# A change to a kernel

A Trainium2 kernel in raw Bass. Each change is traced through the code before it is run; then its result is given, and at the end why.

## The inputs

From the reference program:

~~~python
D_MODEL = 2048
BATCH = 1
SEQ = 256
DEPTH = 1
DEC_BATCH = 8
DEC_SEQ = 1
PAST_LEN = 2048
PAGE_SIZE = 128
GLA_HEADS = 4
GLA_DK = (D_MODEL // 2) // GLA_HEADS
GLA_DV = D_MODEL // GLA_HEADS
GLA_RANK = 16
GLA_TAU = 16
GLA_CHUNK = 64
CONV_DIM = D_MODEL
CONV_WIDTH = 3
PEER_HEADS = 8
N_KEYS = 128
N_EXPERTS = N_KEYS * N_KEYS
PEER_TOPK = 16
DQ_HALF = 128
PEER_BLOCK = 128
EPS = 1e-6
W_IN_WIDTHS = (GLA_HEADS * GLA_DK, GLA_HEADS * GLA_DK, GLA_HEADS * GLA_DV, GLA_HEADS * GLA_DV,
               GLA_RANK, CONV_DIM, CONV_DIM, CONV_DIM, D_MODEL, D_MODEL)
D_IN = sum(W_IN_WIDTHS)
kernel_name = "gla_shortconv_peer_hybrid_step"
_drawn_inputs = setup_inputs
def setup_inputs(seed: int = 0) -> dict:
    key = jax.random.key(seed)
    ks = jax.random.split(key, 20)
    nrm = jax.random.normal
    f32 = jnp.float32
    return {
        "x_prompt": nrm(ks[0], (BATCH, SEQ, D_MODEL), f32),
        "x_sample": nrm(ks[1], (DEC_BATCH, DEC_SEQ, D_MODEL), f32),
        "state_gla": 0.5 * nrm(ks[2], (DEPTH, DEC_BATCH, GLA_HEADS, GLA_DK, GLA_DV), f32),
        "state_conv": nrm(ks[3], (DEPTH, DEC_BATCH, CONV_WIDTH - 1, CONV_DIM), f32),
        "norm1_g": 1.0 + 0.02 * nrm(ks[4], (DEPTH, D_MODEL), f32),
        "w_in": nrm(ks[5], (DEPTH, D_MODEL, D_IN), f32) * D_MODEL ** -0.5,
        "w_alpha_up": nrm(ks[6], (DEPTH, GLA_RANK, GLA_HEADS * GLA_DK), f32) * GLA_RANK ** -0.5,
        "b_alpha": 1.0 + 0.1 * nrm(ks[7], (DEPTH, GLA_HEADS * GLA_DK), f32),
        "gla_norm_g": 1.0 + 0.02 * nrm(ks[8], (DEPTH, GLA_HEADS * GLA_DV), f32),
        "conv_w": nrm(ks[9], (DEPTH, CONV_WIDTH, CONV_DIM), f32) * CONV_WIDTH ** -0.5,
        "conv_b": 0.02 * nrm(ks[10], (DEPTH, CONV_DIM), f32),
        "w_out": nrm(ks[11], (DEPTH, D_MODEL, D_MODEL), f32) * D_MODEL ** -0.5,
        "norm2_g": 1.0 + 0.02 * nrm(ks[12], (DEPTH, D_MODEL), f32),
        "w_query": nrm(ks[13], (DEPTH, D_MODEL, PEER_HEADS * 2 * DQ_HALF), f32) * D_MODEL ** -0.5,
        "sub_keys": nrm(ks[14], (DEPTH, 2, N_KEYS, DQ_HALF), f32) * DQ_HALF ** -0.5,
        "expert_u": nrm(ks[15], (DEPTH, N_EXPERTS, D_MODEL), f32) * D_MODEL ** -0.5,
        "expert_v": 0.1 * nrm(ks[16], (DEPTH, N_EXPERTS, D_MODEL), f32),
        "norm_f_g": 1.0 + 0.02 * nrm(ks[17], (D_MODEL,), f32),
    }
def setup_inputs(seed=0):
    import zlib
    import numpy as np
    out = dict(_drawn_inputs(seed))
    spreads = {}
    factors = {'gla_norm_g': 8.0, 'conv_b': 5.646, 'norm2_g': 8.0, 'norm_f_g': 2.823}
    for name, (base, spread) in spreads.items():
        noise = np.random.default_rng([zlib.crc32(name.encode()), seed]).standard_normal(out[name].shape)
        drawn = base * np.exp(spread * noise) if base else spread * noise
        out[name] = __import__('jax').numpy.asarray(drawn.astype(out[name].dtype))
    for name, factor in factors.items():
        out[name] = (out[name] * factor).astype(out[name].dtype)
    return out
~~~

## The kernel

This version passes the check below. Parts that the changes do not touch are left out, as marked.

~~~python
from contextlib import ExitStack
import concourse.bass as bass
from concourse import mybir
F32 = mybir.dt.float32
F32R = mybir.dt.float32r
U32 = mybir.dt.uint32
ALU = mybir.AluOpType
ACT = mybir.ActivationFunctionType
AX_X = mybir.AxisListType.X
P = 128
EPS = 1e-6
CHUNK = 128
TAU = 16.0
ONE = 1
NEG_BIG = -3.0e38
def hybrid_step(nc, x_prompt, x_sample, state_gla, state_conv, norm1_g, w_in, w_alpha_up, b_alpha,
                gla_norm_g, conv_w, conv_b, w_out, norm2_g, w_query, sub_keys, expert_u, expert_v,
                norm_f_g, y_prompt, y_sample, gla_prompt, conv_prompt, gla_sample, conv_sample):
    D = x_prompt.shape[2]
    TP, TS = x_prompt.shape[1], x_sample.shape[0]
    T = TP + TS
    KT = D // P
    H, DK, DV = state_gla.shape[2:]
    KD = DK // P
    HV = DV // P
    RANK = w_alpha_up.shape[1]
    NKEY = sub_keys.shape[2]
    PH, TOPK = 8, 16
    assert T == 2 * P + TS and KD == 2 and HV == 4 and TS * TOPK == P and NKEY == P
    COL_K = H * DK
    COL_V = 2 * H * DK
    COL_R = COL_V + H * DV
    COL_ALR = COL_R + H * DV
    COL_CB = COL_ALR + RANK
    COL_CC, COL_CX, COL_GA, COL_GB = (COL_CB + D * j for j in (1, 2, 3, 4))
    SIX = (COL_R, COL_GA, COL_CB, COL_CC, COL_CX, COL_GB)
    B_Q, B_K, B_V, B_SIX = 1, 1 + H * KD, 1 + 2 * H * KD, 1 + 2 * H * KD + KT
    SIX_PER_HEAD = 2 * 6 * 2
    B_OUT = B_SIX + H * SIX_PER_HEAD
    B_QRY = B_OUT + KT
    B_END = B_QRY + 2 * PH
    N_PAR = 5 * H + 3
    N_CONSTS, N_LATE_CONSTS = 22, 12
    N_LINKS = 17
    POSTS = 2 * 4 * 2
    def posts(n0):
        n = min(max(n0 + 1 - B_V, 0), KT)
        for b in range(min(max(n0 + 1 - B_SIX, 0), H * SIX_PER_HEAD)):
            n += (b // 2) % 6 not in (2, 3)
        return n + max(n0 + 1 - B_OUT, 0)
    B_LATE = B_QRY + 2
# ... lines 52 to 61 left out
    with ExitStack() as ctx:
        top = (nc.sbuf_base + 63) // 64 * 64
        where = [top]
        def sb_at(name, shape, dt, at):
            return nc.alloc_sbuf_tensor_at(name, shape, dt, offset=at)
        def room(nbytes):
            at = where[0]
            where[0] += (nbytes + 31) // 32 * 32
            assert where[0] <= nc.sbuf_usable_end, (where[0], nc.sbuf_usable_end)
            return at
        def size(shape):
            n = 4
            for s in shape[1:]:
                n *= s
            return n
        def sb(name, shape, dt=F32):
            return sb_at(name, shape, dt, room(size(shape)))
        def sem(name):
            return ctx.enter_context(nc.semaphore(name))
        ident = sb("ident", [P, P])
# ... lines 82 to 130 left out
        S = sb("S", [P, KD, DV])
# ... lines 132 to 153 left out
        bank = [ctx.enter_context(nc.psum_tensor(f"bank{b}", [P, 512], F32)) for b in range(8)]
# ... lines 155 to 172 left out
        pos_f = sb("pos_f", [P, 2, TOPK])
        key_sel = sb("key_sel", [P, 2, TOPK])
        soft = sb("soft", [P, TOPK])
        soft_s = sb("soft_s", [P, 1])
        soft_r = sb("soft_r", [P, 1])
        picks = sb("picks", [P, 2, TOPK])
        wide = sb("wide", [P, 2, PH, TOPK])
        own = sb("own", [P, 2, PH, TOPK])
        own_s = sb("own_s", [P, 2, PH])
        N_BLK = 2 * PH
        idx_all = sb("idx_all", [P, N_BLK * TOPK], U32)
        g_all = sb("g_all", [P, N_BLK * TOPK])
        w_all = sb("w_all", [P, N_BLK * TOPK])
        idx_s = sb("idx_s", [P, PH], U32)
        g_s = sb("g_s", [P, PH])
        w_s = sb("w_s", [P, PH])
        N_DIAG = 8
        diag = [sb(f"diag{s}", [P, P]) for s in range(N_DIAG)]
        diag_s = [sb(f"diag_s{s}", [P, TS]) for s in range(PH)]
        RING = 8
        ring_at = [room(size([P, D])) for _ in range(4)]
        ring_at += [at_raw + 2 * size([P, D]), at_w + 2 * size([P, D]), at_w + 3 * size([P, D]), at_raw + 3 * size([P, D])]
        ring = [sb_at(f"ring{s}", [P, D], F32, at) for s, at in enumerate(ring_at)]
        g_row = sb_at("g_row", [P, D], F32, ring_at[RING - 1])
        raw_lo = [sb_at(f"raw_lo{s}", [P, KT, P], F32R, at_raw + s * size([P, D])) for s in range(2)]
        where[0] = at_act
        xs_rep = sb("xs_rep", [P, D])
        y_sq = sb("y_sq", [P, D])
        gf_row = sb("gf_row", [P, D])
        assert where[0] <= at_raw
        y_tok = x2_tok
        S_U, S_V = 10, 12
        def on_pe(g, s):
            return s % 2 == 0 if g < N_BLK - 1 else s % 3 == 0 and s < 15
        ORDER = (0, 2, 1)
        def sum_bank(t):
            return 0 if t == 1 else 4
        U_, V_, US_, VS_ = "u", "v", "us", "vs"
        turn_of, done_at = {}, {}
        n_by = {"dot": 0, "dve": 0, "pe": 0}
        order_of = []
        for g in range(N_BLK + 1):
            for s in range(TOPK):
                if g < N_BLK:
                    order_of.append((U_, g, s, "dot"))
                if g > 0:
                    order_of.append((V_, g - 1, s, "pe" if on_pe(g - 1, s) else "dve"))
                if g == S_U and s % 2:
                    order_of.append((US_, 0, s // 2, "dot"))
                if g == S_V and s % 2:
                    order_of.append((VS_, 0, s // 2, "pe"))
        for n, (kind, g, s, who) in enumerate(order_of):
            n_by[who] += 1
            turn_of[kind, g, s] = n
            done_at[n] = (who, n_by[who])
        diag_free = [done_at[n][1] for n, (kind, _, _, who) in enumerate(order_of) if kind == V_ and who == "pe"]
        def ring_slot(kind, g, s):
            return turn_of[kind, g, s] % RING
        def landed(kind, g, s):
            return 16 * (turn_of[kind, g, s] // RING + 1)
        def eaten(kind, g, s):
            return done_at[turn_of[kind, g, s]][1]
        v_dram = nc.dram_tensor("v_samples", [TS, D], F32, kind="Internal").ap()
        consts = sem("consts")
        x_in = [sem(f"x_in{t}") for t in range(3)]
        par_in = sem("par_in")
        conv_in = sem("conv_in")
# ... lines 240 to 304 left out
        rep_ready = sem("rep_ready")
        ring_in = [sem(f"ring_in{s}") for s in range(RING)]
        u_used = sem("u_used")
        pe_used = sem("pe_used")
        dve_used = sem("dve_used")
        q_s_ready = sem("q_s_ready")
        wide_ready = sem("wide_ready")
# ... lines 312 to 316 left out
        ws_ready = sem("ws_ready")
        diag_ready = sem("diag_ready")
        diag_s_ready = sem("diag_s_ready")
        sum_ready = sem("sum_ready")
# ... lines 321 to 330 left out
        def m_at(k):
            return k // 4 * 2 + k % 4 // 2 * (KT // 2) + k % 2
        def kv_at(m):
            return kv_even if m % KD == 0 else v_row[m // KD % 2]
        def raw_slot(n0):
            if n0 < B_LATE:
                return n0 % 4, n0 // 4 + 1
            s = n0 % 2
            return s, (B_LATE - 1 - s) // 4 + 1 + (n0 - B_LATE) // 2 + 1
        def raw_loads(n0, i, L):
            return 16 * raw_slot(n0)[1] + i * (16 * (L // 4 if n0 < B_LATE else L // 2))
# ... lines 342 to 367 left out
            def load(n0, src, i=0, L=0):
                s = raw_slot(n0)[0]
                if n0 >= 4:
                    sp.wait_ge(lo_done, (n0 - 3 if n0 < B_LATE else n0 - 1) + i * L)
                sp.dma_start(raw[s][:], src).then_inc(raw_in[s], 16)
# ... lines 373 to 409 left out
        def _(pool):
            g = nc.gpsimd
            n = 0
            def made(ins):
                nonlocal n
                n += 1
                ins.then_inc(consts, 1)
            def ones_where(out, pattern, base, mult, first=None):
                made(g.memset(out, 0.0))
                pool.wait_ge(consts, n)
                made(g.affine_select(out=out, in_=out, compare_op=ALU.not_equal, fill=1.0, base=base,
                                     pattern=pattern, channel_multiplier=mult))
# ... lines 422 to 427 left out
            def sample_rows(m, pat, mult, width):
                made(g.memset(m[:], 1.0))
                pool.wait_ge(consts, n)
                made(g.affine_select(out=m[:], in_=m[:], compare_op=ALU.is_ge, fill=0.0, base=0,
                                     pattern=[[pat, width]], channel_multiplier=mult))
                pool.wait_ge(consts, n)
                made(g.affine_select(out=m[:], in_=m[:], compare_op=ALU.is_ge, fill=0.0, base=TOPK - 1,
                                     pattern=[[-pat, width]], channel_multiplier=-mult))
# ... lines 436 to 455 left out
            with pool.Fori(0, H) as i:
# ... lines 457 to 465 left out
                def load_v(j):
                    g.dma_start(v_row[j % 2][:], v_dram[j:j + 1, bass.ds(i * DV, DV)].partition_broadcast(P)
                                .rearrange("p o v -> p (o v)")).then_inc(v_in[j % 2], 16)
                def load(m):
                    g.dma_start(s_ring[m % 4][:], st_in[:, bass.ds(i, 1), m % KD, m // KD, :]
                                .rearrange("p o v -> p (o v)")).then_inc(s_in[m % 4], 16)
                M = KD * TS
# ... lines 473 to 509 left out
            def free_slot(n):
                if n >= RING:
                    who, count = done_at[n - RING]
                    if who == "dot":
                        pool.wait_ge(u_used, count)
                    elif who == "dve":
                        pool.wait_ge(dve_used, count)
                    else:
                        pool.wait_ge(pe_used, count)
            def fetch(table, kind, g_, s, idx):
                n = turn_of[kind, g_, s]
                free_slot(n)
                g.indirect_dma_start(ring[n % RING][:], None, table,
                                     bass.IndirectOffsetOnAxis(ap=idx, axis=0)).then_inc(ring_in[n % RING], 16)
            for b in range(N_BLK + 1):
                if b < N_BLK:
# ... lines 526 to 540 left out
        def _(act):
            a = nc.scalar
            def hi(n0, i=0, L=0):
                s = raw_slot(n0)[0]
                act.wait_ge(raw_in[s], raw_loads(n0, i, L))
                a.activation(w_hi[n0 % 2][:], raw[s][:], ACT.Copy).then_inc(hi_done, 1)
            def evac_wait(n0, i, L):
                act.wait_ge(post_done, ONE + posts(n0 - 4) + i * (POSTS if L == 24 else L if n0 >= B_V else 0))
            def norm():
                for t in range(3):
                    q = P if t < 2 else TS
                    if t:
                        act.wait_ge(ss_done, t)
                    act.wait_ge(x_in[t], 16)
                    a.activation(sq_junk[0:q, :], x_tok[0:q, t, :], ACT.Square,
                                 accum_out=ssq[0:q, t:t + 1]).then_inc(ss_done, 1)
                act.wait_ge(ms_done, 1)
                a.activation(root[:], mean_sq[:], ACT.Sqrt).then_inc(rt_done, 1)
            def act_parts(p, gcol):
                for k in range(KT):
                    act.wait_ge(tr_done, KT * p + k + 1)
                    a.activation(act_hi[:, k, :], bank[2 + k % 6][:, 0:T], ACT.Copy,
                                 scale=pcol[:, gcol + k:gcol + k + 1]).then_inc(ah_done, 1)
            act.wait_ge(chain, 1)
            norm()
            act.wait_ge(par_T, 1)
            a.activation(pcol[:], bank[2][:, 0:120], ACT.Copy).then_inc(par_ready, 1)
            act.wait_ge(par_T, 2)
            a.activation(keysT[:], bank[3][:, 0:2 * NKEY].rearrange("p (s n) -> p s n", s=2), ACT.Copy).then_inc(par_ready, 1)
            act.wait_ge(par_T, 3)
            a.activation(convT[:], bank[4][:, 0:KT * 2 * TS].rearrange("p (k r) -> p k r", k=KT), ACT.Copy).then_inc(par_ready, 1)
            hi(0)
            act.wait_ge(par_ready, 1)
# ... lines 574 to 576 left out
            hi(2)
            a.activation(alr[0:RANK, :], bank[ACC][0:RANK, 0:T], ACT.Copy).then_inc(acc_read, 1)
            def log_decay(step):
                if step == 0:
                    act.wait_ge(la_ev, H * KD)
                    a.activation(la_tmp[:], la[:], ACT.Abs).then_inc(la_step, 1)
                if step == 1:
                    act.wait_ge(la_step, 1)
                    a.activation(la_tmp[:], la_tmp[:], ACT.Exp, scale=-1.0).then_inc(la_step, 1)
                if step == 2:
                    act.wait_ge(la_step, 2)
                    a.activation(la_tmp[:], la_tmp[:], ACT.Ln, bias=1.0).then_inc(la_step, 1)
            def qkv_block(n0, i, L, out):
                act.wait_ge(mm_done, n0 + 1 + i * L)
                hi(n0 + 2, i, L)
                evac_wait(n0, i, L)
                a.activation(out, bank[ACC + n0 % 2][:, 0:T], ACT.Copy).then_inc(acc_read, 1)
            for b in range(4):
                qkv_block(B_Q + b, 0, 0, qk[:, b, :])
# ... lines 596 to 604 left out
            a.activation(cols[:, :, 6:8], cols[:, :, 4:6], ACT.Exp).then_inc(la_ready, 1)
            a.activation(decS[:], la[:, :, TP:T], ACT.Exp, scale=1.0 / TAU).then_inc(la_ready, 1)
            def chunk_exps(i, c):
                act.wait_ge(decayed, ONE + i * 2 + c)
                if c == 0:
                    act.wait_ge(staged, i * 8 + 2)
                act.wait_ge(o_mm, ONE + i * 2 + c)
                bt = la_h[:, :, c * P:(c + 1) * P]
                for k in range(KD):
                    for out, sc, col in ((dq, 1, 0), (dk, -1, 2), (dk1, -1, 4)):
                        a.activation(out[:, k, :], bt[:, k, :], ACT.Exp, scale=sc / TAU,
                                     bias=cols_h[:, k, col + c:col + c + 1]).then_inc(exps, 1)
                a.activation(dq0[:], bt, ACT.Exp, scale=1.0 / TAU).then_inc(exps, 1)
            def out_norm(i, c):
                q, src = (P, bank[OB]) if c < 2 else (TS, bank[OS])
                junk = o_sb[0:q, :]
                if c < 2:
                    act.wait_ge(o_mm, ONE + i * 2 + c + 1)
                else:
                    act.wait_ge(os_mm, ONE + i * (KD * TS) + KD * TS)
                act.wait_ge(o_tr, ONE + i * 3 + c)
                a.activation(junk, src[0:q, :], ACT.Square, accum_out=gss[0:q, c:c + 1]).then_inc(o_sum, 1)
            def out_scale(i, c):
                q, src = (P, bank[OB]) if c < 2 else (TS, bank[OS])
                act.wait_ge(o_mean, i * 3 + c + 1)
                a.activation(gss[0:q, 3:4], gss[0:q, 3:4], ACT.Sqrt).then_inc(o_root, 1)
                act.wait_ge(o_rstd, i * 3 + c + 1)
                a.activation(o_sb[0:q, :], src[0:q, :], ACT.Copy,
                             scale=gss[0:q, 4:5]).then_inc(o_ready, 1)
            def out_turned(i, c):
                act.wait_ge(o_tr, ONE + i * 3 + c + 1)
                if c == 0:
                    act.wait_ge(head_done, ONE + i)
                w = P if c < 2 else TS
                a.activation(oT[:, :, c * P:c * P + w],
                             bank[KV1 if c < 2 else OB][:, 0:HV * w].rearrange("p (b t) -> p b t", b=HV), ACT.Copy).then_inc(oT_ready, 1)
            with act.Fori(0, H) as i:
                for b in range(SIX_PER_HEAD):
# ... lines 643 to 648 left out
                    q = cg * 2 + half
                    if cg == 0 and t in (1, 2):
                        act.wait_ge(head_done, ONE + i)
                    if t == 0:
                        act.wait_ge(post_done, ONE + posts(n0 - 2) + i * POSTS)
                        a.activation(tR[half][:], src, ACT.Copy)
                        a.activation(tA[half][:], src, ACT.Sigmoid).then_inc(acc_read, 1)
                    elif t == 1:
                        a.activation(gate[:, q, :], src, ACT.Sigmoid).then_inc(acc_read, 1)
                    elif t in (2, 3, 4):
                        out = {2: yb[:, q, :], 3: tA[half][:], 4: tR[half][:]}[t]
                        a.activation(out, src, ACT.Copy).then_inc(acc_read, 1)
                    else:
                        act.wait_ge(post_done, ONE + posts(n0 - 2) + i * POSTS)
# ... lines 663 to 667 left out
                    for c in (0, 1):
                        if b == 8 * c + 4:
                            act.wait_ge(attn_mm, ONE + i * 2 + c + 1)
                            a.activation(k_tok[:], bank[MISC][:, P:3 * P].rearrange("p (k d) -> p k d", k=KD),
                                         ACT.Copy).then_inc(k_read, 1)
                    m = b - 3
                    if 0 <= m < KD * TS:
# ... lines 675 to 677 left out
                        act.wait_ge(v_in[j % 2], i * (16 * TS // 2) + 16 * (j // 2 + 1))
                        if m % KD == 0 and m:
                            act.wait_ge(s_new, ONE + i * (KD * TS) + m - 1)
                        a.activation(kv_at(m)[:], v_row[j % 2][:], ACT.Copy,
                                     scale=k_h[:, m % KD, TP + j:TP + j + 1]).then_inc(kv_ready, 1)
                    for c, at in ((0, 6), (1, 14), (2, 20)):
                        if b == at:
# ... lines 685 to 689 left out
                    if t == 5:
# ... lines 691 to 693 left out
                        a.activation(u_rows[0:2 + TS, q * P:(q + 1) * P], bank[KV1][0:2 + TS, 0:P],
                                     ACT.Copy).then_inc(u_read, 1)
                act.wait_ge(u_read, ONE + i * 4 + 4)
                ch = bass.ds(i * DV, DV)
# ... lines 698 to 702 left out
            for k in range(0, KT, 2):
                act.wait_ge(m_ready, 2 * (k // (KT // H) + 1))
                a.activation(act_hi[:, k:k + 2, :], mT[:, m_at(k):m_at(k) + 2, :], ACT.Copy).then_inc(ah_done, 2)
            with act.Fori(0, 4) as i:
                for b in range(4):
                    qkv_block(B_OUT + b, i, 4, stage[(B_OUT + b) % 2][:])
            act.wait_ge(post_done, ONE + posts(B_QRY - 1))
            def squares(nth, t):
                act.wait_ge(ss_done, nth)
                q = P if t < 2 else TS
                a.activation(x2_junk[0:q, :], x2_tok[0:q, t, :], ACT.Square,
                             accum_out=ssq[0:q, t:t + 1]).then_inc(ss_done, 1)
            squares(3, 2)
            act.wait_ge(ms_done, 2)
            a.activation(root[:, 2:3], mean_sq[:, 2:3], ACT.Sqrt).then_inc(rt_done, 1)
            act_parts(1, 80 + KT)
            squares(4, 0)
            squares(5, 1)
            act.wait_ge(ms_done, 3)
            a.activation(root[:, 0:2], mean_sq[:, 0:2], ACT.Sqrt).then_inc(rt_done, 1)
            def query_out(h):
                for half in range(2):
                    n0 = B_QRY + 2 * h + half
                    act.wait_ge(mm_done, n0 + 1)
                    src = bank[ACC + n0 % 2]
                    a.activation(q_s[:, half, h, :], src[:, TP:T], ACT.Copy).then_inc(q_s_ready, 1)
                    a.activation(stage[n0 % 2][:, 0:TP], src[:, 0:TP], ACT.Copy).then_inc(acc_read, 1)
            def query_hi(h):
                for half in range(2):
                    n0 = B_QRY + 2 * h + half
                    act.wait_ge(mm_done, n0 - 1)
                    hi(n0)
            def soft_exp(nth, rows):
                act.wait_ge(soft_in, nth + 1)
                a.activation(soft[0:rows, :], soft[0:rows, :], ACT.Exp).then_inc(soft_e, 1)
            def y_norm(t):
                q, nth = P if t < 2 else TS, ORDER.index(t)
                act.wait_ge(y_sum, 4 * nth + 4)
                if nth:
                    act.wait_ge(y_ss, nth)
                a.activation(y_sq[0:q, :], y_tok[0:q, t, :], ACT.Square,
                             accum_out=ssq[0:q, t:t + 1]).then_inc(y_ss, 1)
                act.wait_ge(y_mean, nth + 1)
                a.activation(root[0:q, t:t + 1], mean_sq[0:q, t:t + 1], ACT.Sqrt).then_inc(y_root, 1)
            n_diag = 0
            query_out(0)
            query_hi(1)
            soft_exp(0, P)
            query_out(1)
            query_hi(2)
            soft_exp(1, P)
            query_out(2)
            n_soft = 2
            for b in range(1, N_BLK + 1):
                blk = slice((b - 1) * TOPK, b * TOPK)
                act.wait_ge(u_used, eaten(U_, b - 1, TOPK - 1))
                a.activation(w_all[:, blk], w_all[:, blk], ACT.Gelu).then_inc(gelu_done, 1)
                if b == S_U + 1:
                    act.wait_ge(u_used, eaten(US_, 0, PH - 1))
                    a.activation(w_s[:], w_s[:], ACT.Gelu).then_inc(ws_gelu, 1)
                act.wait_ge(w_ready, b)
                for s in range(TOPK):
                    if not on_pe(b - 1, s):
                        continue
                    if n_diag >= N_DIAG:
                        act.wait_ge(pe_used, diag_free[n_diag - N_DIAG])
                    col = (b - 1) * TOPK + s
                    a.activation(diag[n_diag % N_DIAG][:], ident[:], ACT.Copy,
                                 scale=w_all[:, col:col + 1]).then_inc(diag_ready, 1)
                    n_diag += 1
                if b == S_U + 1:
                    act.wait_ge(ws_ready, 1)
                    for s in range(PH):
                        a.activation(diag_s[s][:], gather8[:], ACT.Copy, scale=w_s[:, s:s + 1]).then_inc(diag_s_ready, 1)
                if b + 2 < PH:
                    query_hi(b + 2)
                if b + 1 < N_BLK:
                    soft_exp(n_soft, P)
                    n_soft += 1
                if b + 2 < PH:
                    query_out(b + 2)
                if b == 6:
                    for j in range(4):
                        act.wait_ge(rep_mm, j + 1)
                        a.activation(xs_rep[:, j * 512:(j + 1) * 512], bank[j][:], ACT.Copy).then_inc(rep_ready, 1)
                if b == 7:
                    soft_exp(n_soft, PH * TS)
                    n_soft += 1
                if b == 9:
                    y_norm(0)
                if b == S_V + 1:
                    y_norm(2)
            y_norm(1)
            act.wait_ge(u_out, ONE + 32 * H)
            act.wait_ge(S_out, ONE + 16 * H)
        @block.vector
        def _(dve):
            v = nc.vector
            count = [0]
            def lo(n0, i=0, L=0):
                s = raw_slot(n0)[0]
                dve.wait_ge(hi_done, n0 + 1 + i * L)
                v.tensor_tensor(w_lo[n0 % 2][:], raw[s][:], w_hi[n0 % 2][:].bitcast(F32),
                                ALU.subtract).then_inc(lo_done, 1)
            def norm(p, src, out):
                dve.wait_ge(ss_done, 3 * p + 3)
                v.tensor_scalar(mean_sq[:], ssq[:], 1.0 / D, EPS, ALU.mult, ALU.add).then_inc(ms_done, 1)
                dve.wait_ge(rt_done, p + 1)
                v.reciprocal(rstd[:], root[:]).then_inc(rs_done, 1)
                dve.wait_ge(rs_done, p + 1)
                for t in range(3):
                    q = P if t < 2 else TS
                    v.tensor_scalar(out[0:q, t, :], src[0:q, t, :], rstd[0:q, t:t + 1], None,
                                    ALU.mult).then_inc(xn_done, 1)
            def act_parts(p, gcol):
                for k in range(KT):
                    dve.wait_ge(ah_done, (2 * p) * KT + k + 1)
                    v.scalar_tensor_tensor(out=act_lo[:, k, :], in0=bank[2 + k % 6][:, 0:T],
                                           scalar=pcol[:, gcol + k:gcol + k + 1],
                                           in1=act_hi[:, k, :].bitcast(F32),
                                           op0=ALU.mult, op1=ALU.subtract).then_inc(al_done, 1)
# ... lines 824 to 833 left out
            for m in range(H * KD):
                dve.wait_ge(la_mm, m + 1)
                v.tensor_scalar(la[:, m, :], bank[2 + m % 6][:, 0:T],
                                pcol[:, 80 + 2 * KT + m:81 + 2 * KT + m], None, ALU.add).then_inc(la_ev, 1)
            for b in range(3):
                lo(B_Q + b + 2)
# ... lines 840 to 845 left out
            for m in range(H * KD):
                if m == H * KD // 2:
                    lo(B_Q + 5)
                for c in range(2):
                    run = la[:, m, c * P:(c + 1) * P]
                    v.tensor_tensor_scan(run, attn[:], run, 0.0, ALU.mult, ALU.add).then_inc(chain, 1)
            dve.wait_ge(chain, N0 + 1 + 2 * H * KD)
            mid = la[:, :, P // 2 - 1:P // 2 + P:P]
# ... lines 854 to 862 left out
            def v_copy(n0, i, L):
                dve.wait_ge(v_tr, n0 - B_V + 1 + i * L)
                col = bass.ds((n0 - B_V) * P + i * (L * P), P) if L else slice((n0 - B_V) * P, (n0 - B_V + 1) * P)
                src = bank[MISC + n0 % 2]
                v.tensor_copy(v_tok[:, 0:2, col], src[:, 0:2 * P].rearrange("p (t c) -> p t c", t=2))
                v.tensor_copy(v_tok[0:TS, 2, col], src[0:TS, 2 * P:3 * P]).then_inc(post_done, 1)
            with dve.Fori(0, 4) as i:
                for b in range(4):
                    lo(B_V + b + 2, i, 4)
                    v_copy(B_V + b, i, 4)
            def head_step(i, b, link):
# ... lines 874 to 927 left out
                for c, at in ((0, 6), (1, 14), (2, 20)):
                    if b == at:
# ... lines 930 to 932 left out
                        v.tensor_scalar(gss[0:q_, 3:4], gss[0:q_, c:c + 1], 1.0 / DV, EPS, ALU.mult,
                                        ALU.add).then_inc(o_mean, 1)
                    if b == at + 1:
                        q_ = P if c < 2 else TS
# ... lines 937 to 945 left out
                M = KD * TS
                m = b - 3
                if 0 <= m < M:
                    dve.wait_ge(kv_ready, ONE + i * M + m + 1)
                    dve.wait_ge(s_in[m % 4], i * 64 + 16 * (m // 4) + 16)
                    v.scalar_tensor_tensor(out=s_ring[m % 4][:], in0=s_ring[m % 4][:],
                                           scalar=decS_h[:, m % KD, m // KD:m // KD + 1], in1=kv_at(m)[:],
                                           op0=ALU.mult, op1=ALU.add).then_inc(s_new, 1)
            with dve.Fori(0, H) as i:
                links = [0]
                base = N0 + 1 + 2 * H * KD
                def link(ins):
                    links[0] += 1
                    ins.then_inc(chain, 1)
                    dve.wait_ge(chain, i * N_LINKS + base + links[0])
# ... lines 961 to 965 left out
                for half in (0, 1):
                    v.tensor_tensor(mT[:, bass.ds(i * 2 + half * (KT // 2), 2), :], yb[:, 2 * half:2 * half + 2, :],
                                    gate[:, 2 * half:2 * half + 2, :], ALU.add).then_inc(m_ready, 1)
                assert links[0] == N_LINKS, links[0]
                dve.wait_ge(os_mm, ONE + i * (KD * TS) + KD * TS)
# ... lines 971 to 976 left out
            def x_add(n0, i, L):
                if n0 == B_OUT:
                    dve.wait_ge(x2_in, 32)
                dve.wait_ge(v_tr, KT + n0 - B_OUT + 1 + i * L)
                col = bass.ds((n0 - B_OUT) * P + i * (L * P), P)
                src = bank[MISC + n0 % 2]
                v.tensor_tensor(x2_tok[:, 0:2, col], src[:, 0:2 * P].rearrange("p (t c) -> p t c", t=2),
                                x2_tok[:, 0:2, col], ALU.add)
                v.tensor_tensor(x2_tok[0:TS, 2, col], src[0:TS, 2 * P:3 * P], x2_tok[0:TS, 2, col],
                                ALU.add).then_inc(post_done, 1)
            with dve.Fori(0, 4) as i:
                for b in range(4):
                    lo(B_OUT + b + 2, i, 4)
                    x_add(B_OUT + b, i, 4)
            def inverse_roots(nth, cols_):
                dve.wait_ge(ss_done, (4, 6)[nth])
                v.tensor_scalar(mean_sq[:, cols_], ssq[:, cols_], 1.0 / D, EPS, ALU.mult, ALU.add).then_inc(ms_done, 1)
                dve.wait_ge(rt_done, 2 + nth)
                v.reciprocal(rstd[:, cols_], root[:, cols_]).then_inc(rs_done, 1)
                dve.wait_ge(rs_done, 2 + nth)
# ... lines 997 to 1004 left out
            def chained(ins):
                links[0] += 1
                ins.then_inc(chain, 1)
                dve.wait_ge(chain, links[0])
            def scores(h):
                for half in range(2):
                    n0 = B_QRY + 2 * h + half
                    src = bank[MISC + n0 % 2]
                    dve.wait_ge(v_tr, 2 * KT + n0 - B_QRY + 1)
                    v.tensor_scalar(sc0[h % 2][:, half, :], src[:, 0:P], rstd[:, 0:1], None, ALU.mult)
                    v.tensor_scalar(sc1[:, h, half, :], src[:, P:2 * P], rstd[:, 1:2], None, ALU.mult).then_inc(post_done, 1)
            def query_lo(n0):
                s = raw_slot(n0)[0]
                dve.wait_ge(hi_done, n0 + 1)
                v.tensor_tensor(raw_lo[s][:], raw[s][:], w_hi[n0 % 2][:].bitcast(F32), ALU.subtract).then_inc(lo_done, 1)
            def top8(work, turn):
                eight = slice(8 * turn, 8 * turn + 8)
                for src, vals, at in work:
                    ins = v.max(vals[:, eight], src)
                chained(ins)
                for src, vals, at in work:
                    ins = v.max_index(at[:, eight], vals[:, eight], src)
                chained(ins)
                if turn == 0:
                    for src, vals, at in work:
                        ins = v.match_replace(src, vals[:, eight], src, NEG_BIG)
                    chained(ins)
            def best_keys(src, r):
                work = [(src[r, s, :], val[r, s, :], key_u[r, s, :]) for s in range(2)]
                top8(work, 0)
                top8(work, 1)
            def best_pairs(r, rows):
                chained(v.tensor_tensor(cand[r, :].rearrange("p (a b) -> p a b", a=TOPK),
                                        val[r, 0, :].unsqueeze(2).broadcast_to([rows, TOPK, TOPK]),
                                        val[r, 1, :].unsqueeze(1).broadcast_to([rows, TOPK, TOPK]), ALU.add))
                work = [(cand[r, :], best[r, :], pos[r, :])]
                top8(work, 0)
                top8(work, 1)
                v.tensor_tensor(soft[r, :], best[r, :], best[r, 0:1].broadcast_to([rows, TOPK]),
                                ALU.subtract).then_inc(soft_in, 1)
            def pick(r, rows):
# ... lines 1046 to 1060 left out
                chained(ins)
                for s in range(2):
                    ins = v.tensor_reduce(key_sel[r, s, :], hot[s][r, :, :], AX_X, ALU.add)
                chained(ins)
            def soft_norm(nth, r):
                dve.wait_ge(soft_e, nth + 1)
                chained(v.tensor_reduce(soft_s[r, :], soft[r, :], AX_X, ALU.add))
                chained(v.reciprocal(soft_r[r, :], soft_s[r, :]))
            every = slice(0, P)
            def keys_of(b):
                dve.wait_ge(post_done, ONE + posts(B_QRY + 2 * (b % PH) + 1))
                best_keys(sc0[b % 2] if b < PH else sc1[:, b - PH], every)
            def pairs_of(b):
                best_pairs(every, P)
            def experts_of(b):
                blk = slice(b * TOPK, (b + 1) * TOPK)
                pick(every, P)
                v.scalar_tensor_tensor(out=idx_all[:, blk], in0=key_sel[:, 0, :], scalar=float(NKEY),
                                       in1=key_sel[:, 1, :], op0=ALU.mult, op1=ALU.add)
                soft_norm(b if b < 9 else b + 1, every)
                v.tensor_scalar(g_all[:, blk], soft[:], soft_r[:], None, ALU.mult).then_inc(retrieved, 1)
            def dot(b, s):
                k = ring_slot(U_, b, s)
                dve.wait_ge(ring_in[k], landed(U_, b, s))
                v.tensor_tensor_reduce(ring[k][:], ring[k][:], xn_tok[:, b // PH, :], 1.0, 0.0, ALU.mult,
                                       ALU.add, w_all[:, b * TOPK + s:b * TOPK + s + 1]).then_inc(u_used, 1)
            def dot_s(s):
                k = ring_slot(US_, 0, s)
                if s == 0:
                    dve.wait_ge(rep_ready, 4)
                dve.wait_ge(ring_in[k], landed(US_, 0, s))
                v.tensor_tensor_reduce(ring[k][:], ring[k][:], xs_rep[:], 1.0, 0.0, ALU.mult, ALU.add,
                                       w_s[:, s:s + 1]).then_inc(u_used, 1)
            def weigh(b, s):
                k, t = ring_slot(V_, b, s), b // PH
                dve.wait_ge(ring_in[k], landed(V_, b, s))
                if eaten(V_, b, s) > 1:
                    dve.wait_ge(dve_used, eaten(V_, b, s) - 1)
                v.scalar_tensor_tensor(out=y_tok[:, t, :], in0=ring[k][:], scalar=w_all[:, b * TOPK + s:b * TOPK + s + 1],
                                       in1=y_tok[:, t, :], op0=ALU.mult, op1=ALU.add).then_inc(dve_used, 1)
            def weights_of(b):
                blk = slice(b * TOPK, (b + 1) * TOPK)
                dve.wait_ge(gelu_done, b + 1)
                v.tensor_tensor(w_all[:, blk], w_all[:, blk], g_all[:, blk], ALU.mult).then_inc(w_ready, 1)
                dve.wait_ge(w_ready, b + 1)
            def row_tile(t):
                q = P if t < 2 else TS
                v.scalar_tensor_tensor(out=xn_tok[0:q, t, :], in0=x2_tok[0:q, t, :], scalar=rstd[0:q, t:t + 1],
                                       in1=g_row[0:q, :], op0=ALU.mult, op1=ALU.mult).then_inc(h2_ready, 1)
            def y_add(t):
                q, nth = P if t < 2 else TS, ORDER.index(t)
                dve.wait_ge(sum_ready, nth + 1)
                if t < 2:
                    dve.wait_ge(dve_used, max(eaten(V_, t * PH + PH - 1, s) for s in range(TOPK) if not on_pe(t * PH + PH - 1, s)))
                for j in range(4):
                    part = y_tok[0:q, t, j * 512:(j + 1) * 512]
                    v.tensor_tensor(part, bank[sum_bank(t) + j][0:q, :], part, ALU.add).then_inc(y_sum, 1)
            def y_mean_of(t):
                q, nth = P if t < 2 else TS, ORDER.index(t)
                dve.wait_ge(y_ss, nth + 1)
                v.tensor_scalar(mean_sq[0:q, t:t + 1], ssq[0:q, t:t + 1], 1.0 / D, EPS, ALU.mult,
                                ALU.add).then_inc(y_mean, 1)
            def y_scale(t):
                q, nth = P if t < 2 else TS, ORDER.index(t)
                if t == 0:
                    dve.wait_ge(row_in, 32)
                dve.wait_ge(y_root, nth + 1)
                v.reciprocal(rstd[0:q, t:t + 1], root[0:q, t:t + 1]).then_inc(y_rstd, 1)
                dve.wait_ge(y_rstd, nth + 1)
                v.scalar_tensor_tensor(out=y_tok[0:q, t, :], in0=y_tok[0:q, t, :], scalar=rstd[0:q, t:t + 1],
                                       in1=gf_row[0:q, :], op0=ALU.mult, op1=ALU.mult).then_inc(y_ready, 1)
            R = PH * TS
            some = slice(0, R)
            def sample_step(s):
                if s == 9:
                    dve.wait_ge(s_scores, 1)
                    chained(v.tensor_copy(sc0[0][some], bank[0][some, 0:2 * P].rearrange("p (s c) -> p s c", s=2)))
                    best_keys(sc0[0], some)
                if s == 11:
                    best_pairs(some, R)
                if s == 13:
                    pick(some, R)
                    v.scalar_tensor_tensor(out=picks[some, 0, :], in0=key_sel[some, 0, :], scalar=float(NKEY),
                                           in1=key_sel[some, 1, :], op0=ALU.mult, op1=ALU.add)
                    soft_norm(9, some)
                    chained(v.tensor_scalar(picks[some, 1, :], soft[some, :], soft_r[some, :], None, ALU.mult))
                    for m in range(2):
                        ins = v.tensor_tensor(wide[some, m], picks[some, m, :].unsqueeze(1).broadcast_to([R, PH, TOPK]),
                                              same_h[some, :].unsqueeze(2).broadcast_to([R, PH, TOPK]), ALU.mult)
                    ins.then_inc(wide_ready, 1)
            def sample_own():
                dve.wait_ge(spread_mm, 1)
                for m in range(2):
                    ins = v.tensor_tensor(own[:, m], bank[1][:, m * P:(m + 1) * P].rearrange("p (h k) -> p h k", h=PH),
                                          own16[:].unsqueeze(1).broadcast_to([P, PH, TOPK]), ALU.mult)
                chained(ins)
                chained(v.tensor_reduce(own_s[:], own[:], AX_X, ALU.add))
                v.tensor_copy(idx_s[:], own_s[:, 0])
                v.tensor_copy(g_s[:], own_s[:, 1]).then_inc(s_picked, 1)
            scores(0)
            keys_of(0)
            pairs_of(0)
            experts_of(0)
            dve.wait_ge(row_in, 16)
            dve.wait_ge(tr_done, 2 * KT)
            row_tile(0)
            query_lo(B_QRY + 2)
            query_lo(B_QRY + 3)
            dve.wait_ge(h2_ready, 1)
            for b in range(N_BLK + 1):
                for s in range(TOPK):
                    if b < N_BLK:
                        dot(b, s)
                    if b > 0:
                        if s == 0:
                            weights_of(b - 1)
                            if b == S_U + 1:
                                dve.wait_ge(ws_gelu, 1)
                                v.tensor_tensor(w_s[:], w_s[:], g_s[:], ALU.mult).then_inc(ws_ready, 1)
                        if not on_pe(b - 1, s):
                            weigh(b - 1, s)
                    if b == S_U and s % 2:
                        dot_s(s // 2)
                    if b == 0:
                        if s in (0, 1):
                            row_tile((1, 2)[s])
                        if s == 1:
                            scores(1)
                        if s == 2:
                            dve.wait_ge(h2_ready, 3)
                            keys_of(1)
                        if s == 4:
                            pairs_of(1)
                        if s == 6:
                            experts_of(1)
                        if s in (8, 10):
                            query_lo(B_QRY + 4 + (s == 10))
                        if s == 14:
                            scores(2)
                    elif b + 1 < N_BLK:
                        if s == 1:
                            keys_of(b + 1)
                        if s == 4:
                            pairs_of(b + 1)
                        if s == 7:
                            experts_of(b + 1)
                        if b + 2 < PH:
                            if s in (2, 5):
                                query_lo(B_QRY + 2 * (b + 2) + (s == 5))
                            if s == 14:
                                scores(b + 2)
                    if b == 7 and s in (9, 11, 13):
                        sample_step(s)
                    if b == 8 and s == 9:
                        sample_own()
                    for t, at in ((0, 9), (2, S_V + 1)):
# ... lines 1217 to 1227 left out
        def _(pe):
            mm = nc.tensor.matmul
            tr = nc.tensor.transpose
            def turn(p, src):
                for k in range(KT):
# ... lines 1233 to 1235 left out
                    for t in range(3):
                        q = P if t < 2 else TS
                        if k == 0 and t in (0, 2):
                            if p == 0 or t == 2:
                                pe.wait_ge(xn_done, 3 + p)
                            else:
                                pe.wait_ge(post_done, ONE + posts(B_QRY - 1))
                        ins = tr(b[:, t * P:t * P + q], src[t][0:q, t, k * P:(k + 1) * P], ident[0:q, 0:q])
                    ins.then_inc(tr_done, 1)
            def project(n0, i=0, L=0, parts_from=None):
# ... lines 1246 to 1249 left out
                for k in range(KT):
                    hi_, lo_ = w_hi[n0 % 2][:, k, :], w_lo[n0 % 2][:, k, :]
                    if parts_from is not None and k % 2 == 0:
                        pe.wait_ge(al_done, parts_from + k + 2)
                    mm(out, hi_, act_hi[:, k, :], start=(k == 0), stop=False)
# ... lines 1255 to 1257 left out
            def to_tokens(n0, i=0, L=0):
                pe.wait_ge(acc_read, ONE + n0 + 1 + i * L)
                pe.wait_ge(post_done, ONE + posts(n0 - 2) + i * L)
                b = bank[MISC + n0 % 2]
                st = stage[n0 % 2]
                for t in range(2):
                    tr(b[:, t * P:(t + 1) * P], st[:, t * P:(t + 1) * P], ident[:])
                mm(b[0:TS, 2 * P:3 * P], st[:, TP:T], ident[:], start=True, stop=True).then_inc(v_tr, 1)
            pe.wait_ge(consts, N_CONSTS)
            pe.wait_ge(par_in, 16 * N_PAR)
            tr(bank[2][:, 0:120], prow[0:120, :], ident[0:120, 0:120]).then_inc(par_T, 1)
            pe.wait_ge(keys_in, 16)
            for s in range(2):
                ins = tr(bank[3][:, s * P:(s + 1) * P], krow[:, s, :], ident[:])
            ins.then_inc(par_T, 1)
            pe.wait_ge(conv_in, 16)
            R = 2 * TS
            for k in range(KT):
                ins = tr(bank[4][:, k * R:(k + 1) * R], crow[0:R, k * P:(k + 1) * P], ident[0:R, 0:R])
            ins.then_inc(par_T, 1)
            pe.wait_ge(par_ready, 3)
# ... lines 1279 to 1303 left out
            def head_step(i, b):
                M = KD * TS
# ... lines 1306 to 1372 left out
            def scores(n0):
                pe.wait_ge(acc_read, ONE + n0 + 1)
                pe.wait_ge(post_done, ONE + posts(n0 - 2))
                b, st, s = bank[MISC + n0 % 2], stage[n0 % 2], (n0 - B_QRY) % 2
                for t in range(2):
                    ins = mm(b[:, t * P:(t + 1) * P], st[:, t * P:(t + 1) * P], keysT[:, s, :], start=True, stop=True)
                ins.then_inc(v_tr, 1)
            def query(n0):
                pe.wait_ge(lo_done, n0 + 1)
                pe.wait_ge(acc_read, ONE + n0 - 1)
                out, lo_ = bank[ACC + n0 % 2][:, 0:T], raw_lo[raw_slot(n0)[0]]
                for k in range(KT):
                    hi_ = w_hi[n0 % 2][:, k, :]
                    mm(out, hi_, act_hi[:, k, :], start=(k == 0), stop=False)
                    mm(out, hi_, act_lo[:, k, :], start=False, stop=False)
                    ins = mm(out, lo_[:, k, :], act_hi[:, k, :], start=False, stop=(k == KT - 1))
                ins.then_inc(mm_done, 1)
            def weigh(b, s, nth, first, final):
                k, t = ring_slot(V_, b, s), b // PH
                pe.wait_ge(diag_ready, nth + 1)
                pe.wait_ge(ring_in[k], landed(V_, b, s))
                for j in range(4):
                    ins = mm(bank[sum_bank(t) + j][:], diag[nth % N_DIAG][:], ring[k][:, j * 512:(j + 1) * 512],
                             start=first, stop=final)
                ins.then_inc(pe_used, 1)
            def weigh_s(s):
                k = ring_slot(VS_, 0, s)
                if s == 0:
                    pe.wait_ge(diag_s_ready, PH)
                    pe.wait_ge(y_sum, 4)
                pe.wait_ge(ring_in[k], landed(VS_, 0, s))
                for j in range(4):
                    ins = mm(bank[sum_bank(2) + j][0:TS, :], diag_s[s][:], ring[k][:, j * 512:(j + 1) * 512],
                             start=(s == 0), stop=(s == PH - 1))
                ins.then_inc(pe_used, 1)
            for half in range(2):
                project(B_QRY + half, parts_from=None if half else 2 * KT)
# ... lines 1410 to 1416 left out
            R = PH * TS
            nth = 0
            for b in range(1, N_BLK + 1):
                for s in range(TOPK):
                    if on_pe(b - 1, s):
# ... lines 1422 to 1427 left out
                        if final:
                            pe.wait_ge(pe_used, eaten(V_, b - 1, s))
                            pe.sem_inc(sum_ready, 1)
                    if b == S_V and s % 2:
                        weigh_s(s // 2)
                        if s // 2 == PH - 1:
                            pe.wait_ge(pe_used, eaten(VS_, 0, PH - 1))
                            pe.sem_inc(sum_ready, 1)
                    if b + 2 < PH:
# ... lines 1437 to 1464 left out
_INS = ["x_prompt", "x_sample", "state_gla", "state_conv", "norm1_g", "w_in", "w_alpha_up", "b_alpha",
        "gla_norm_g", "conv_w", "conv_b", "w_out", "norm2_g", "w_query", "sub_keys", "expert_u", "expert_v",
        "norm_f_g"]
def kernel(**inputs):
# ... lines 1469 to 1473 left out
    for name in _INS:
        x = np.ascontiguousarray(inputs[name])
        arrays[f"in_{name}"] = x
        args.append(nc.dram_tensor(f"in_{name}", x.shape, mybir.dt.from_np(x.dtype), kind="ExternalInput").ap())
    xp, xs, sg, sc = (inputs[n].shape for n in _INS[:4])
    outs = [xp, xs, (sg[0], xp[0], *sg[2:]), (sc[0], xp[0], *sc[2:]), sg, sc]
    for n, shape in enumerate(outs):
        args.append(nc.dram_tensor(f"out_{n}", tuple(shape), F32, kind="ExternalOutput").ap())
# ... lines 1482 to 1485 left out
~~~

## The check

Each version is built for the chip and then run in the instruction-level simulator with its race detector on. The run must end, and the outputs must be finite and agree with the reference within bounds. A version can fail by a data race, a semaphore race, a deadlock, NaN or inf, wrong values, a read of memory that it has not written, or a refusal by the build. The simulator fills memory that was never written with NaN and refuses most reads of bytes that still belong to an earlier tile.

## Change 1, to the kernel above

~~~diff
--- before.py
+++ after.py
@@ -203,7 +203,7 @@
         y_tok = x2_tok
         S_U, S_V = 10, 12
         def on_pe(g, s):
-            return s % 2 == 0 if g < N_BLK - 1 else s % 3 == 0 and s < 15
+            return s >= 0
         ORDER = (0, 2, 1)
         def sum_bank(t):
             return 0 if t == 1 else 4
@@ -744,7 +744,13 @@
                              accum_out=ssq[0:q, t:t + 1]).then_inc(y_ss, 1)
                 act.wait_ge(y_mean, nth + 1)
                 a.activation(root[0:q, t:t + 1], mean_sq[0:q, t:t + 1], ACT.Sqrt).then_inc(y_root, 1)
-            n_diag = 0
+            def make_diags(b, first):
+                for s in range(first, first + N_DIAG):
+                    n, col = b * TOPK + s, b * TOPK + s
+                    if n >= N_DIAG:
+                        act.wait_ge(pe_used, diag_free[n - N_DIAG])
+                    a.activation(diag[n % N_DIAG][:], ident[:], ACT.Copy,
+                                 scale=w_all[:, col:col + 1]).then_inc(diag_ready, 1)
             query_out(0)
             query_hi(1)
             soft_exp(0, P)
@@ -761,24 +767,17 @@
                     act.wait_ge(u_used, eaten(US_, 0, PH - 1))
                     a.activation(w_s[:], w_s[:], ACT.Gelu).then_inc(ws_gelu, 1)
                 act.wait_ge(w_ready, b)
-                for s in range(TOPK):
-                    if not on_pe(b - 1, s):
-                        continue
-                    if n_diag >= N_DIAG:
-                        act.wait_ge(pe_used, diag_free[n_diag - N_DIAG])
-                    col = (b - 1) * TOPK + s
-                    a.activation(diag[n_diag % N_DIAG][:], ident[:], ACT.Copy,
-                                 scale=w_all[:, col:col + 1]).then_inc(diag_ready, 1)
-                    n_diag += 1
+                if b + 2 < PH:
+                    query_hi(b + 2)
+                make_diags(b - 1, 0)
+                if b + 1 < N_BLK:
+                    soft_exp(n_soft, P)
+                    n_soft += 1
+                make_diags(b - 1, N_DIAG)
                 if b == S_U + 1:
                     act.wait_ge(ws_ready, 1)
                     for s in range(PH):
                         a.activation(diag_s[s][:], gather8[:], ACT.Copy, scale=w_s[:, s:s + 1]).then_inc(diag_s_ready, 1)
-                if b + 2 < PH:
-                    query_hi(b + 2)
-                if b + 1 < N_BLK:
-                    soft_exp(n_soft, P)
-                    n_soft += 1
                 if b + 2 < PH:
                     query_out(b + 2)
                 if b == 6:
@@ -1091,13 +1090,6 @@
                 dve.wait_ge(ring_in[k], landed(US_, 0, s))
                 v.tensor_tensor_reduce(ring[k][:], ring[k][:], xs_rep[:], 1.0, 0.0, ALU.mult, ALU.add,
                                        w_s[:, s:s + 1]).then_inc(u_used, 1)
-            def weigh(b, s):
-                k, t = ring_slot(V_, b, s), b // PH
-                dve.wait_ge(ring_in[k], landed(V_, b, s))
-                if eaten(V_, b, s) > 1:
-                    dve.wait_ge(dve_used, eaten(V_, b, s) - 1)
-                v.scalar_tensor_tensor(out=y_tok[:, t, :], in0=ring[k][:], scalar=w_all[:, b * TOPK + s:b * TOPK + s + 1],
-                                       in1=y_tok[:, t, :], op0=ALU.mult, op1=ALU.add).then_inc(dve_used, 1)
             def weights_of(b):
                 blk = slice(b * TOPK, (b + 1) * TOPK)
                 dve.wait_ge(gelu_done, b + 1)
@@ -1110,8 +1102,6 @@
             def y_add(t):
                 q, nth = P if t < 2 else TS, ORDER.index(t)
                 dve.wait_ge(sum_ready, nth + 1)
-                if t < 2:
-                    dve.wait_ge(dve_used, max(eaten(V_, t * PH + PH - 1, s) for s in range(TOPK) if not on_pe(t * PH + PH - 1, s)))
                 for j in range(4):
                     part = y_tok[0:q, t, j * 512:(j + 1) * 512]
                     v.tensor_tensor(part, bank[sum_bank(t) + j][0:q, :], part, ALU.add).then_inc(y_sum, 1)
@@ -1177,8 +1167,6 @@
                             if b == S_U + 1:
                                 dve.wait_ge(ws_gelu, 1)
                                 v.tensor_tensor(w_s[:], w_s[:], g_s[:], ALU.mult).then_inc(ws_ready, 1)
-                        if not on_pe(b - 1, s):
-                            weigh(b - 1, s)
                     if b == S_U and s % 2:
                         dot_s(s // 2)
                     if b == 0:
~~~

### Trace

1. Hunks in order.
   - `on_pe` becomes `return s >= 0`, true for every s in 0..15. It feeds `order_of`, `done_at` and `diag_free`.
   - ACT: `n_diag` gives way to `make_diags(b, first)`, which fills `diag[n % 8]`, waits `pe_used` and increments `diag_ready`.
   - ACT loop: `query_hi(b + 2)` moves before the diagonals, and `soft_exp` sits between two halves of eight.
   - DVE: `weigh` is removed, with its waits on `ring_in` and `dve_used` and its update of `y_tok`.
   - DVE: `y_add` loses its `dve_used` wait.
   - DVE: the `weigh` call is removed from the loop.

2. Do the ring turns change? `order_of` appends one V entry per (g, s) whoever takes it, so `turn_of`, `ring_slot` and `landed` are as before. Only `who` changes: V entries are now "pe", giving 256 plus 8 VS entries. `free_slot` therefore takes only the "dot" and "pe" branches, and `dve_used` is neither incremented nor awaited in the printed lines. Pool still waits for the actual consumer.

3. Do `diag_free` and `make_diags` agree? `diag_free` lists only V_ entries, in order, so its index is 16*g + s, equal to `n`. Its values are PE counts that include VS.
   - First trip, b=0, first=0: n=0..7, no wait.
   - First=8: n=8 waits `diag_free[0]` = 1, n=15 waits `diag_free[7]` = 8.
   - Middle, block 12: the first half waits the last eight V of block 11. At g=12 VS(0) follows V(11,1), as PE's `weigh_s(s // 2)` follows the weigh at odd s, so V(11,2) is count 180 on both sides.
   - Last: n=255 waits `diag_free[247]` = 256.

   Each diagonal slot is rewritten only after its reader completed.

4. Can ACT and PE block each other on the second half? In trip b, n for s=8 needs PE to have done V(b-1,0), which needs its diagonal (first half) and its ring slot. Call the turn of U(b,0) B. V(b-1,7) is B+15 and reuses the slot of V(b-1,3); U(b,7) at B+14 needs U(b,3) eaten. So ACT passes the second half once DVE has done dots 0..3 and PE weights 0..7. For U(b,0) at B, the slot was held by U(b-1,12), already eaten before the Gelu.

5. Does `soft_exp` between the halves close a cycle? At b=1, `soft_exp(2)` needs `soft_in` 3, from `pairs_of(2)` at DVE s=4. U(1,4) is at B+8 and reuses U(1,0). Earlier V(0,3) at B+7 reuses slot B-1. At g=0 there are no V entries, so that is U(0,15), eaten; in later blocks it is V(b-2,15), whose diagonal was made in the previous trip. DVE s=7 waits `soft_e`, which ACT gives before its second half. Had it stayed after both halves, dots 5 and 6 would still suffice for V(b-1,7). No cycle either way.

6. The whole of block b-1 must finish before Gelu in trip b. U(b-1,15) follows V(b-2,14), which needs V(b-2,10) eaten, or V(b-2,11) for b = 11 and 13; its diagonal is in the second half of trip b-1, issued before the Gelu. At b=10, US adds turns every odd s, but `dot_s(0)` waits only `rep_ready`, produced in trip 6. At b=16 only V turns exist; V(15,8) reuses V(15,0), so eight slots and eight diagonals advance together.

7. Is the moved `query_hi(b + 2)` safe? It waits `mm_done` of n0-1, i.e. the query two earlier, whose PE matmul had waited `lo_done`. So both PE and DVE are finished with `w_hi[n0 % 2]`. That query was already awaited by `query_out(b + 1)`, in the previous trip or, for b=1, before the loop, so the move adds no late wait; `raw_in` keeps its count because `raw_loads` goes by `n0`.

8. `query_out(b + 2)` now follows a half that needs PE weights 0..7 of the same trip. PE's `scores` waits `acc_read` from it. If PE called `scores` for b+2 at s below 7, before V(b-1,7), both would stop. The positions are in left-out lines after `if b + 2 < PH:`. DVE gives the second `lo` at s=5 and reads scores at s=14, which fits a late call but does not fix it.

9. `y_norm(0)` ends trip 9, after diagonals for block 8. DVE's `y_mean_of` and `y_scale` wait `y_ss` and `y_root`; by step 4, and by the `soft_exp` between the halves, which needs `pairs_of` at DVE s=4, they must come at s of 4 or more. Their positions are in left-out lines too. The sample `soft_exp` in trip 7 is fed at s=11 and awaited at s=13, so it passes.

10. What replaces the removed `y_tok` updates? PE accumulates every expert in `bank[sum_bank(t) + j]`, and `y_add` adds that to `x2_tok`, still the residual. Blocks 0..7 use banks 4..7, blocks 8..15 banks 0..3, VS banks 4..7 after `y_sum` 4. `y_add` waits `sum_ready`, raised after `pe.wait_ge(pe_used, eaten(V_, b - 1, s))`, hence on completion. The removed `max(...)` would have had an empty sequence; its removal is needed.

11. Does PE start and stop at the right s? `first` and `final` are computed in left-out lines. The old last PE columns were 14 in block 7 and 12 in block 15; now both are 15. If `final` were a literal, `sum_ready` would come early. The printed lines do not show it; elsewhere such values come from `on_pe` and `eaten`.

12. Do first writes to banks 0..3 by block 8 still follow `sample_own`'s read of bank 1? `diag_ready` for n=128 needs `w_ready` 9, incremented by DVE in block 9 after that read in block 8. DVE is strict FIFO, so completion of the later one covers it. Two engines on one bank would be a collision by the Trainium skill's PSUM page; this chain keeps them apart.

13. Did anything on DVE lean on the removed `weigh`? `weights_of` waits `w_ready`, itself following `gelu_done`; `y_scale` reads `y_tok` after ACT's `y_sum` and `y_root` chain; the `experts_of` intermediates use `chained`. The operands of `make_diags` are those of the old activation, and PE's matmul form is unchanged. No new memory is allocated.

14. Weighing: no certain fault appears. The riskiest new access is the rewrite of `diag[n % N_DIAG]` within one block, closed by `act.wait_ge(pe_used, diag_free[n - N_DIAG])`. Remaining risks are a deadlock through unseen PE or y positions, then a literal `final`. The forecast is a pass.

Verdict before the run: it passes the check (chance of passing: 77 in 100).

### Result

The version passed the check. It also gave the right result on a Trainium2 chip.

## Why change 1 passed

A near version deadlocked:

~~~text
DeadlockException: Deadlock detected!
simulate(): machine quiescent with 20 timeline(s) still parked — deadlock:
  core 0 I-10419: parked on SemWait { wait: SyncWait { sync_type: semaphore, id: 115, ant_name: Some("lo_done"), wait_mode: sem_ge_imm, wait_value: Some(152), wait_reg: None }, receive_overhead_ns: 12 }
  core 0 I-1131: parked on SemWait { wait: SyncWait { sync_type: semaphore, id: 190, ant_name: Some("u_used"), wait_mode: sem_ge_imm, wait_value: Some(20), wait_reg: None }, receive_overhead_ns: 8 }
[cut]
~~~

From that version to this one:

~~~diff
--- before.py
+++ after.py
@@ -745,5 +745,11 @@
                 act.wait_ge(y_mean, nth + 1)
                 a.activation(root[0:q, t:t + 1], mean_sq[0:q, t:t + 1], ACT.Sqrt).then_inc(y_root, 1)
-            n_diag = 0
+            def make_diags(b, first):
+                for s in range(first, first + N_DIAG):
+                    n, col = b * TOPK + s, b * TOPK + s
+                    if n >= N_DIAG:
+                        act.wait_ge(pe_used, diag_free[n - N_DIAG])
+                    a.activation(diag[n % N_DIAG][:], ident[:], ACT.Copy,
+                                 scale=w_all[:, col:col + 1]).then_inc(diag_ready, 1)
             query_out(0)
             query_hi(1)
@@ -762,22 +768,15 @@
                     a.activation(w_s[:], w_s[:], ACT.Gelu).then_inc(ws_gelu, 1)
                 act.wait_ge(w_ready, b)
-                for s in range(TOPK):
-                    if not on_pe(b - 1, s):
-                        continue
-                    if n_diag >= N_DIAG:
-                        act.wait_ge(pe_used, diag_free[n_diag - N_DIAG])
-                    col = (b - 1) * TOPK + s
-                    a.activation(diag[n_diag % N_DIAG][:], ident[:], ACT.Copy,
-                                 scale=w_all[:, col:col + 1]).then_inc(diag_ready, 1)
-                    n_diag += 1
+                if b + 2 < PH:
+                    query_hi(b + 2)
+                make_diags(b - 1, 0)
+                if b + 1 < N_BLK:
+                    soft_exp(n_soft, P)
+                    n_soft += 1
+                make_diags(b - 1, N_DIAG)
                 if b == S_U + 1:
                     act.wait_ge(ws_ready, 1)
                     for s in range(PH):
                         a.activation(diag_s[s][:], gather8[:], ACT.Copy, scale=w_s[:, s:s + 1]).then_inc(diag_s_ready, 1)
-                if b + 2 < PH:
-                    query_hi(b + 2)
-                if b + 1 < N_BLK:
-                    soft_exp(n_soft, P)
-                    n_soft += 1
                 if b + 2 < PH:
                     query_out(b + 2)
~~~

The easiest place to break is trip `b = 1` on ACT, the first whose sixteen diagonals exceed the eight slots. The diagonal for `n = 15` waits `diag_free[7]` = 8, so PE must finish V(0,7), turn 31. Pool issues U(1,7), turn 30, before it. That fetch reuses the slot of U(1,3), turn 22, and waits `u_used` 20. DVE reaches `dot(1, 3)` only after `query_lo(B_QRY + 6)` at `s == 2`, which waits `hi_done` 152, given by `query_hi(3)`.

The near version put `query_hi(b + 2)` behind all sixteen diagonals, closing the ring. Its message fits: the park on `u_used` 20 is Pool's wait. `B_QRY` is 145, so the park on `lo_done` 152 is PE's `query(151)`, which waits for that same low part. ACT's and DVE's own parked waits are in the cut part.

Here `query_hi(b + 2)` stands before `make_diags(b - 1, 0)`, and that line breaks the ring. It waits `mm_done` only for the previous head's queries, already awaited by `query_out`. The rule comes from the code: an in-order engine must issue what DVE needs to reach a point before a wait that depends on DVE reaching that point. In the original kernel at most eight diagonals per block meant a rewrite waited only on an earlier block.

Moving `soft_exp` alone was not run; by the printed turns it does not decide the deadlock.

The trace in hindsight. Steps 3 and 4 did most of the work, but the trace reached the pass without the real hazard. Step 4 stops at "DVE has done dots 0..3" and omits `query_lo` at `s == 2`, which needs `query_hi` before dot 3. Step 7 examines the moved line's waits, not who needs it.

False: step 4, "the slot was held by U(b-1,12)": for b = 1 it is U(0,8), for b = 11 U(10,13), for b = 13 U(12,13). Also in step 4, "V(b-1,7) is B+15 and reuses the slot of V(b-1,3)" fails where the turns differ: for b = 10 and 12 it is B+18 and reuses U(b,4), so dots 0..4 are needed, and for b = 16 it is B+7 and reuses V(14,15). Step 5, "in later blocks it is V(b-2,15)": for b = 11 turn B-1 is US(0,7), for b = 13 VS(0,7). Step 6, "`dot_s(0)` waits only `rep_ready`": it also waits `ring_in[k]`.

Steps 8, 9 and 11 rested on left-out lines. The pass settles that the `scores` and y positions do not deadlock and that `first` and `final` give correct sums; the chip result was right as well.

To carry over. When one engine's batch outgrows its slots and so waits on consumption within the same batch, follow that wait through the shared ring to every engine, and check that whatever those engines need from the batching engine to get that far is issued before it.
